# A change to a kernel

A Trainium2 kernel in raw Bass. Each change is traced through the code before it is run; then its result is given, and at the end why.

## The inputs

From the reference program:

~~~python
D_MODEL = 1024
BATCH = 1
SEQ = 1024
DEPTH = 1
DEC_BATCH = 8
DEC_SEQ = 1
PAST_LEN = 1024
PAGE_SIZE = 128
H_A = 4
DK_A = 32
DV_A = 64
GATE_RANK = 16
GATE_TAU = 16.0
GLA_CHUNK = 64
H_D = 12
DH_D = 64
DIL_CONFIGS = ((128, 1), (512, 4), (2048, 16))
MAX_WINDOW = 2048
N_BUCKETS = 32
MAX_DISTANCE = 2048
N_EXPERTS = 16
N_EXPERT_GROUPS = 4
TOP_K = 2
D_FF_EXPERT = 512
EPS = 1e-6
MIX_WIDTH = H_A * DV_A + H_D * DH_D
PROJ_SIZES = (H_A * DK_A, H_A * DK_A, H_A * DV_A, GATE_RANK, H_A * DV_A, H_D * DH_D, H_D * DH_D, H_D * DH_D)
D_IN = sum(PROJ_SIZES)
kernel_name = "hymba_gla_dilated_moe_step"
_drawn_inputs = setup_inputs
def setup_inputs(seed: int = 0) -> dict:
    key = jax.random.key(seed)
    ks = jax.random.split(key, 32)
    f32 = jnp.float32
    win = min(MAX_WINDOW, PAST_LEN)
    def nrm(k, shape, s):
        return jax.random.normal(k, shape, f32) * s
    return {
        "x_prompt": nrm(ks[0], (BATCH, SEQ, D_MODEL), 1.0),
        "x_sample": nrm(ks[1], (DEC_BATCH, DEC_SEQ, D_MODEL), 1.0),
        "state_gla": nrm(ks[2], (DEPTH, DEC_BATCH, H_A, DK_A, DV_A), 1.0),
        "cache_win_k": nrm(ks[3], (DEPTH, DEC_BATCH, win, H_D, DH_D), 1.0),
        "cache_win_v": nrm(ks[4], (DEPTH, DEC_BATCH, win, H_D, DH_D), 1.0),
        "c_prompt": nrm(ks[5], (BATCH, D_MODEL), 1.0),
        "c_sample": nrm(ks[6], (DEC_BATCH, D_MODEL), 1.0),
        "w_ada": nrm(ks[7], (DEPTH, D_MODEL, 6 * D_MODEL), 0.3 * D_MODEL ** -0.5),
        "b_ada": nrm(ks[8], (DEPTH, 6 * D_MODEL), 0.02),
        "norm1_g": 1.0 + nrm(ks[9], (DEPTH, D_MODEL), 0.02),
        "norm2_g": 1.0 + nrm(ks[10], (DEPTH, D_MODEL), 0.02),
        "w_in": nrm(ks[11], (DEPTH, D_MODEL, D_IN), D_MODEL ** -0.5),
        "w_gate_up": nrm(ks[12], (DEPTH, GATE_RANK, H_A * DK_A), GATE_RANK ** -0.5),
        "b_gate": nrm(ks[13], (DEPTH, H_A * DK_A), 0.1),
        "gla_norm_g": 1.0 + nrm(ks[14], (DEPTH, H_A * DV_A), 0.02),
        "w_o": nrm(ks[15], (DEPTH, MIX_WIDTH, D_MODEL), MIX_WIDTH ** -0.5),
        "rel_bias": nrm(ks[16], (N_BUCKETS, H_D), 0.5),
        "router_w": nrm(ks[17], (D_MODEL, N_EXPERTS), D_MODEL ** -0.5),
        "router_b": nrm(ks[18], (N_EXPERTS,), 0.01),
        "moe_w_gate": nrm(ks[19], (DEPTH, N_EXPERTS, D_MODEL, D_FF_EXPERT), D_MODEL ** -0.5),
        "moe_w_up": nrm(ks[20], (DEPTH, N_EXPERTS, D_MODEL, D_FF_EXPERT), D_MODEL ** -0.5),
        "moe_w_down": nrm(ks[21], (DEPTH, N_EXPERTS, D_FF_EXPERT, D_MODEL), D_FF_EXPERT ** -0.5),
        "final_norm_g": 1.0 + nrm(ks[22], (D_MODEL,), 0.02),
    }
def setup_inputs(seed=0):
    import zlib
    import numpy as np
    out = dict(_drawn_inputs(seed))
    spreads = {}
    factors = {'cache_win_k': 3.79,
     'cache_win_v': 3.056,
     'gla_norm_g': 38.232,
     'rel_bias': 3.68,
     'final_norm_g': 7.814,
     'norm2_g': 4.261}
    for name, (base, spread) in spreads.items():
        noise = np.random.default_rng([zlib.crc32(name.encode()), seed]).standard_normal(out[name].shape)
        drawn = base * np.exp(spread * noise) if base else spread * noise
        out[name] = __import__('jax').numpy.asarray(drawn.astype(out[name].dtype))
    for name, factor in factors.items():
        out[name] = (out[name] * factor).astype(out[name].dtype)
    return out
~~~

## The kernel

This version passes the check below. Parts that the changes do not touch are left out, as marked.

~~~python
import concourse.bass as bass
from concourse import mybir
from contextlib import ExitStack
F32 = mybir.dt.float32
F16 = mybir.dt.float16
I32 = mybir.dt.int32
U32 = mybir.dt.uint32
ALU = mybir.AluOpType
ACT = mybir.ActivationFunctionType
AX_X = mybir.AxisListType.X
P = 128
D = 1024
KC = D // P
S = 1024
NB = 8
PT = S // P
NT = PT + 1
TOK = S + NB
HA, DK, DV = 4, 32, 64
# ... lines 20 to 23 left out
QW = HD * DH
NE, NG, PG = 16, 4, 4
# ... lines 26 to 31 stand in the diff
GN = S + P - 1
CK = 256
NEG = -1e30
WS = 1024.0
# ... lines 36 to 46 left out
A_SMALL = (CONST_COLS + 31) // 32 * 32
A_MOD = A_SMALL + 1184
# ... lines 49 to 56 left out
A_STAGE = ARENA - 3 * PIECE
class Steps:
    def __init__(self, eng, sem):
        self.eng, self.sem, self.n, self.at, self.turn, self.per = eng, sem, 0, 0, None, 0
    def value(self):
        return self.n if self.turn is None else self.turn * self.per + self.n
    def done(self, ins, wait=True):
        ins.then_inc(self.sem, 1)
        self.n += 1
        if wait:
            self.eng.wait_ge(self.sem, self.value())
    def enter(self, turn, per):
        self.turn, self.per, self.at = turn, per, self.n
    def leave(self, turns):
        assert self.n - self.at == self.per, (self.n - self.at, self.per)
        self.turn = None
        self.n = self.at + turns * self.per
def build(nc, x_prompt, x_sample, state_gla, cache_win_k, cache_win_v, c_prompt, c_sample, w_ada, b_ada, norm1_g,
# ... lines 75 to 79 left out
    yp = y_prompt.rearrange("a s d -> (a s) d")
    ys = y_sample.rearrange("a s d -> (a s) d")
# ... lines 82 to 96 left out
    slot_rows = nc.dram_tensor("slot_rows", [SLOTS, D], F32, kind="Internal").ap()
    with ExitStack() as ctx:
        def sem(name):
            return ctx.enter_context(nc.semaphore(name))
        arena = ctx.enter_context(nc.sbuf_tensor("arena", [P, ARENA], F32))
        banks = ctx.enter_context(nc.psum_tensor("banks", [P, 8 * 512], F32))
        ids = ctx.enter_context(nc.sbuf_tensor("ids", [P, 2 * NT + NT + 2], U32))
        etab = ctx.enter_context(nc.sbuf_tensor("etab", [1, NE + 1], I32))
        gidx = ctx.enter_context(nc.sbuf_tensor("gidx", [P, 1], U32))
        def V(off, cols, rows=P):
            return arena[0:rows, off:off + cols]
        def C(name, rows=P):
            o, w = _cols[name]
            return V(A_CONST + o, w, rows)
        def bank(b, cols=512, rows=P, n=1):
            return banks[0:rows, 512 * b:512 * b + cols]
# ... lines 113 to 136 left out
        ss, rs = V(o_ss, NT * HA), V(o_rs, NT * HA)
        den, mx, nmx = V(o_den, 2 * PT), V(o_mx, 2), V(o_nmx, 2)
        rden = V(o_rden, 2 * PT)
        w12 = V(o_w12, 2 * NT)
        mod = V(A_MOD, 6 * D, 33)
        SH1, SC1, G1, SH2, SC2, G2 = range(6)
# ... lines 143 to 145 left out
        def modrow(i, rows=33):
            return mod[0:rows, i * D:(i + 1) * D]
        def rows_of(t):
            return P if t < PT else NB
# ... lines 150 to 219 left out
        xr = [V(a1 + s * D, D) for s in range(2)]; a1 += 2 * D
# ... lines 221 to 223 left out
        bcG1, bcA2, bcS2 = (V(a1 + i * D, D) for i in range(3)); a1 += 3 * D
# ... lines 225 to 232 left out
        sco, sel, msel, tA, tB, one1, one2, both = (R(RE) for _ in range(8))
# ... lines 234 to 241 left out
        X1 = V(A_X1, NT * D).rearrange("p (t n) -> p t n", t=NT)
        g2b = V(A_G2, D)
        m0 = A_MOE
        w_hi, w_lo = [], []
        for s in range(2):
# ... lines 247 to 252 stand in the diff
        assert m0 + 3 * FF <= A_STAGE
        stage = [V(A_STAGE + r * PIECE, PIECE) for r in range(3)]
        xg = V(A_MOD, D)
        xgTh = V(A_MOD + D, D // 2).bitcast(F16).rearrange("p (k n) -> p k n", k=KC)
# ... lines 257 to 272 stand in the diff
        cum_ps = sem("cum_ps"); edec_ok = sem("edec_ok"); scaled_ok = sem("scaled_ok"); gT_ps = sem("gT_ps")
        k2T_ok = sem("k2T_ok"); q4T_ok = sem("q4T_ok"); blk_ok = sem("blk_ok"); att_ps = sem("att_ps")
# ... lines 275 to 286 left out
        ohb_ok = sem("ohb_ok"); qb_ps = sem("qb_ps"); slog_ok = sem("slog_ok"); sprod = sem("sprod")
        selfd_ok = sem("selfd_ok"); slT_ps = sem("slT_ps"); smax_ok = sem("smax_ok"); sexp_ok = sem("sexp_ok")
# ... lines 289 to 307 stand in the diff
        @block.sync
        def _(sp):
# ... lines 310 to 314 left out
            def load_ada(j, s):
                sp.dma_start(wa[s], w_ada_v[:, :, bass.ds(j * 512, 512)]).then_inc(ada_in[s], 16)
                sp.dma_start(ba[s], b_ada[0:1, bass.ds(j * 512, 512)].partition_broadcast(33)).then_inc(ada_in[s], 16)
            for s in range(3):
                load_ada(s, s)
            sp.dma_start(nrm[:, 0:D], norm1_g[0:1, :].partition_broadcast(33)).then_inc(vec_in, 16)
            sp.dma_start(nrm[:, D:2 * D], norm2_g[0:1, :].partition_broadcast(33)).then_inc(vec_in, 16)
            sp.dma_start(gng, gla_norm_g[0:1, :].partition_broadcast(P)).then_inc(vec_in, 16)
            sp.dma_start(V(o_wgu, P, RANK), w_gate_up[0]).then_inc(vec_in, 16)
            sp.dma_start(arena[RANK:RANK + 1, o_wgu:o_wgu + P], b_gate[0:1, :]).then_inc(vec_in, 16)
            rb_v = router_b.rearrange("(a n) -> a n", a=1)
            sp.dma_start(V(o_rb, NE), rb_v.partition_broadcast(P)).then_inc(vec_in, 16)
            with sp.Fori(0, 3) as i:
                for s in range(3):
                    sp.wait_ge(ada_added, i * 3 + (s + 1))
                    sp.nop(nofuse=True)
                    load_ada(i * 3 + (s + 3), s)
            for t in range(NT):
                if t >= 2:
                    sp.wait_ge(hT_ps, t - 1)
                sp.dma_start(xt[t % 2][0:rows_of(t)], xp[t * P:(t + 1) * P] if t < PT else xs).then_inc(x_in[t % 2], 16)
# ... lines 336 to 350 left out
            def load_w(c):
                for g in range(3):
                    sp.dma_start(wP[:, :, g], w_pair[:, :, g, bass.ds(c * P, P)]).then_inc(wP_in, 16)
# ... lines 354 to 357 left out
            def pair_dmas(c, last, more):
                sp.wait_ge(qkv_ok, c * NT + NT)
                sp.nop(nofuse=True)
                sp.dma_start(kp_v[:, :, bass.ds(c * P, P)], qkv[:, 0:PT, 128:256]).then_inc(kv_out, 16)
                sp.dma_start(vp_v[:, :, bass.ds(c * P, P)], qkv[:, 0:PT, 256:384]).then_inc(kv_out, 16)
# ... lines 363 to 380 left out
            for h in range(2):
                sp.dma_start(slot_rows[NE * P:, 512 * h:512 * h + 512].rearrange("(t p) n -> p t n", p=P),
                             zeros.unsqueeze(1).broadcast_to([P, MT - NE, 512])).then_inc(rows_zero, 16)
# ... lines 384 to 388 left out
            sp.wait_ge(rows_zero, 32)
# ... lines 390 to 393 left out
            def load_cache(dst, src, b, s_in):
                sp.dma_start(dst[:, 0], src[b, 896:1024]).then_inc(s_in, 16)
                sp.dma_start(dst[0:96, 1], src[b, 512:896].rearrange("(n r) d -> n r d", r=4)[:, 0]).then_inc(s_in, 16)
                sp.dma_start(dst[96:128, 1], src[b, 0:512].rearrange("(n r) d -> n r d", r=16)[:, 0]).then_inc(s_in, 16)
# ... lines 398 to 405 left out
            def load_piece(e, p):
                if p < 4:
                    src = (wg_flat, wu_flat)[p // 2][bass.ds(e * D + (p % 2) * (D // 2), D // 2), :]
                else:
                    src = wd_flat[bass.ds(e * FF + (p % 2) * (FF // 2), FF // 2), :]
                n = FF if p < 4 else D
                sp.dma_start(stage[p % 3].rearrange("p (k n) -> p k n", n=n), src.rearrange("(k p) n -> p k n", p=P))\
                  .then_inc(piece_in[p % 3], 16)
            sp.dma_start(wO, w_o_v).then_inc(wO_in, 16)
# ... lines 415 to 454 stand in the diff
            stage_end(pool, 0)
# ... lines 456 to 461 left out
            def keep_values(c):
                pool.wait_ge(oT_ps, c + 1)
                pool.wait_ge(qkv_ok, c * NT + NT)
                pool.nop(nofuse=True)
                nc.gpsimd.tensor_copy(vcur, qkv[:, 0:PT, 256:384]).then_inc(v_ok, 1)
            with pool.Fori(0, PAIRS - 1) as c:
                keep_values(c)
# ... lines 469 to 480 stand in the diff
                n = rows_of(t)
                for j in range(2):
# ... lines 483 to 493 stand in the diff
                pool.wait_ge(gi_in, t * 16 + 16)
# ... lines 495 to 509 stand in the diff
            A = nc.scalar.activation
            eps = C("eps")
            act.wait_ge(const_in, 16)
            act.wait_ge(crow_in, 48)
            A(csig, crow, ACT.Exp, scale=-1.0).then_inc(neg_exp_c, 1)
            act.wait_ge(csT_ps, 1)
            A(csT.rearrange("p k m -> p (k m)"), bank(7, KC * 33), ACT.Copy).then_inc(csT_ok, 1)
            for t in range(NT):
# ... lines 518 to 524 stand in the diff
                    A(hTh[:, :, (t - 1) * P:t * P], banks[:, 512 * b:512 * b + 1024].rearrange("p (k n) -> p k n", k=KC),
                      ACT.Copy).then_inc(hT_hi, 1)
            act.wait_ge(hT_ps, NT)
            A(hTh[:, :, S:TOK], bank(2 * (PT % 2), KC * NB).rearrange("p (k n) -> p k n", k=KC), ACT.Copy).then_inc(hT_hi, 1)
            stage_end(act, 0)
            act.wait_ge(wG_in, 32)
            A(wGh, wG, ACT.Copy, scale=WS).then_inc(whi_ok, 1)
            for t in range(NT):
                n = rows_of(t)
                act.wait_ge(gproj_ps, t + 1)
                A(proj[0:n, t, 0:512], bank(4 + 2 * (t % 2), 512, n), ACT.Copy, scale=1.0 / WS).then_inc(gprojA, 1)
# ... lines 536 to 542 left out
            A(sT1, sT1, ACT.Ln, bias=C("one", NB)).then_inc(lnz_ok, 1)
            act.wait_ge(cum_ps, 1)
            ed = Steps(act, edec_ok)
            ed.done(A(E[0], banks[:, 0:D], ACT.Exp), wait=False)
            ed.done(A(E[1], banks[:, 0:D], ACT.Exp, scale=-1.0), wait=False)
            ed.done(A(E[2], banks[:, 1024:1024 + D], ACT.Exp), wait=False)
            ed.done(A(E[3], banks[:, 2048:2048 + D], ACT.Exp), wait=False)
            ed.done(A(eblast, bank(6, PT), ACT.Exp), wait=False)
            ed.done(A(sA, sL, ACT.Exp), wait=False)
            act.wait_ge(gT_ps, 1)
            A(k2T, banks[:, 0:D], ACT.Copy).then_inc(k2T_ok, 1)
            for t in range(PT):
# ... lines 555 to 557 left out
                A(attS[t % 2], bank(t % 2), ACT.Copy).then_inc(att_cp, 1)
                act.wait_ge(og_ps, t + 1)
                A(oG[:, t], bank(2 + t % 2, 256), ACT.Copy).then_inc(og_cp, 1)
            act.wait_ge(so_ps, 1)
            act.wait_ge(cleared, 5)
            A(oG[0:NB, PT], bank(0, 256, NB), ACT.Copy).then_inc(og_cp, 1)
# ... lines 564 to 567 left out
            A(rs, ss, ACT.Sqrt, scale=1.0 / DV, bias=eps).then_inc(ostd_ok, 1)
            A(tG, proj[:, :, 528:784], ACT.Exp, scale=-1.0).then_inc(rexp_ok, 1)
            act.wait_ge(ogT_ps, 1)
            for c in range(2):
                lk.done(A(mixT[:, c, 0:S], banks[:, 1024 * c:1024 * c + D], ACT.Copy), wait=False)
                lk.done(A(mixT[:, c, S:TOK], bank(4 + c, NB), ACT.Copy), wait=False)
# ... lines 574 to 579 left out
            def store_qkv(c, t, b):
                n = rows_of(t)
                act.wait_ge(qkv_ps, c * NT + (t + 1))
                A(qkv[0:n, t], bank(b, 384, n), ACT.Copy, scale=1.0 / WS).then_inc(qkv_ok, 1)
            def store_kT(c):
                act.wait_ge(qkT_ps, c + 1)
                A(kT, banks[:, 1024:2048], ACT.Copy).then_inc(kT_ok, 1)
            def attend(c, last):
                act.wait_ge(qkv_ok, c * NT + NT)
                qs_ = qkv[0:NB, PT].rearrange("p (g n) -> p g n", g=3)
                A(sqk[:, :, bass.ds(c * P, P)], qs_[:, 0:2], ACT.Copy).then_inc(sq_ok, 1)
                A(sqv[:, bass.ds(c * P, P)], qs_[:, 2], ACT.Copy).then_inc(sq_ok, 1)
                def exp_tile(a):
# ... lines 593 to 596 left out
                    A(pB[a % 2][:, 0:n], sB[a % 2][:, 0:n], ACT.Exp, bias=nmx[:, a % 2:a % 2 + 1],
                      accum_out=den[:, a:a + 1]).then_inc(p_ok, 1)
                exp_tile(0)
                for a in range(16):
# ... lines 601 to 606 left out
                    A(pTB[a % 2][:, 0:n], bank(4, n), ACT.Copy).then_inc(pt0_ok, 1)
# ... lines 608 to 620 left out
                A(mixT[:, bass.ds(c + 2, 1), 0:512].rearrange("p a (t n) -> p (a t) n", t=4),
                  bank(4).rearrange("p (t n) -> p t n", t=4)[:, :, ::-1], ACT.Copy).then_inc(pair_act, 1)
# ... lines 623 to 632 left out
            A(srow, srow, ACT.Exp, bias=V(o_stat + 1, 1, NB * HD), accum_out=V(o_stat + 2, 1, NB * HD)).then_inc(sexp_ok, 1)
            act.wait_ge(spT_ps, 1)
            lk.done(A(spT.rearrange("p c n -> p (c n)"), bank(6, 192), ACT.Copy), wait=False)
            A(pselfT, bank(7, NB * HD, NB), ACT.Copy).then_inc(spT_ok, 1)
# ... lines 637 to 645 stand in the diff
                w = n
                A(h2T[:, :, 0:w], banks[:, 2048:2048 + KC * w].rearrange("p (k n) -> p k n", k=KC), ACT.Copy).then_inc(h2T_ok, 1)
            act.wait_ge(lr_ps, NT)
# ... lines 649 to 667 stand in the diff
                A(hidTh.rearrange("p k n -> p (k n)"), bank(4), ACT.Copy).then_inc(hidT_hi, 1)
                high_rows(t + 1)
                split(2)
                split(3)
                act.wait_ge(y_ps, t + 1)
                act.wait_ge(yrow_out, t * 16 + 16)
                A(yM[:, 0:512], bank(5), ACT.Copy, scale=1.0 / WS).then_inc(yA_cp, 1)
                act.wait_ge(yA_cp, t + 2)
                act.wait_ge(yB_cp, t + 2)
                act.dma_start(slot_rows[bass.ds(t * P, P), :], yM).then_inc(yrow_out, 16)
                split(4)
                split(5)
            def expert(e, s, last):
                start = act.value_load(etab[0:1, bass.ds(e, 1)], min_val=0, max_val=MT - 1)
                end = act.value_load(etab[0:1, bass.ds(e + 1, 1)], min_val=1, max_val=MT)
                tile(start, (lambda p: None) if last else (lambda p: split_piece(e + 1, 1 - s, p)))
# ... lines 684 to 691 stand in the diff
                expert(i * 2 + 1, 1, False)
            expert(NE - 2, 0, False)
            expert(NE - 1, 1, True)
# ... lines 695 to 705 stand in the diff
            lk = Steps(dve, dve_link)
            cl = Steps(dve, cleared)
# ... lines 708 to 723 left out
            with dve.Fori(0, 4) as i:
                ad.enter(i, 3)
                for s in range(3):
                    dve.wait_ge(ada_ps, i * 3 + (s + 1))
                    ad.done(v.tensor_tensor(mod[:, bass.ds(i * 1536 + s * 512, 512)], bank(4 + s, 512, 33), ba[s], ALU.add), wait=False)
                ad.leave(4)
            dve.wait_ge(ada_added, 12)
            dve.wait_ge(vec_in, 96)
            mo = Steps(dve, mod_ok)
            mo.done(v.scalar_tensor_tensor(out=modrow(SC1), in0=modrow(SC1), scalar=1.0, in1=nrm[:, 0:D], op0=ALU.add, op1=ALU.mult))
            mo.done(v.scalar_tensor_tensor(out=modrow(SC2), in0=modrow(SC2), scalar=1.0, in1=nrm[:, D:2 * D], op0=ALU.add, op1=ALU.mult))
            def low_hT(t):
                n, b = rows_of(t), 2 * (t % 2)
                dve.wait_ge(hT_hi, t + 1)
                v.tensor_tensor(hTl[:, :, t * P:t * P + n], banks[:, 512 * b:512 * b + KC * n].rearrange("p (k n) -> p k n", k=KC),
                                hTh[:, :, t * P:t * P + n], ALU.subtract).then_inc(hT_ok, 1)
# ... lines 740 to 752 stand in the diff
            stage_end(dve, 0)
# ... lines 754 to 758 left out
            v.scalar_tensor_tensor(out=wGl, in0=wG, scalar=WS, in1=wGh, op0=ALU.mult, op1=ALU.subtract).then_inc(wlo_ok, 1)
            for t in range(NT):
                n = rows_of(t)
                dve.wait_ge(gproj_ps, t + 1)
                v.tensor_scalar(proj[0:n, t, 512:GW], bank(5 + 2 * (t % 2), GW - 512, n), 1.0 / WS, None, ALU.mult).then_inc(gprojB, 1)
# ... lines 764 to 907 left out
            v.tensor_tensor(selfd.rearrange("p (b h) -> p b h", b=NB), selfl.unsqueeze(1).broadcast_to([NB, NB, HD]),
                            C("diag8", NB).rearrange("p (b h) -> p b h", b=NB), ALU.mult).then_inc(selfd_ok, 1)
            for b in range(NB):
# ... lines 911 to 918 left out
                v.tensor_reduce(lg[:, :, HD * b:HD * b + HD], prod.rearrange("p (c h d) -> p c h d", c=2, h=HD), AX_X,
                                ALU.add).then_inc(slog_ok, 1)
            dve.wait_ge(slT_ps, 1)
            n = NB * HD
            lk.done(v.scalar_tensor_tensor(out=srow[:, 0:CK], in0=bank(4, CK, n), scalar=DH ** -0.5, in1=sbias[:, 0:CK],
                                           op0=ALU.mult, op1=ALU.add), wait=False)
# ... lines 925 to 932 left out
            v.tensor_tensor(pself, srow[:, CK:CK + 1].broadcast_to([n, NB]), C("seq8", n), ALU.mult).then_inc(sp_ok, 1)
# ... lines 934 to 938 left out
            for t in range(NT):
# ... lines 940 to 960 stand in the diff
            bcE = lambda a, k: a.unsqueeze(2).broadcast_to([P, a.shape[1], k])
            dve.wait_ge(rexp2, 2)
            lk.done(v.tensor_scalar(sco, sco, 1.0, None, ALU.add))
            lk.done(v.reciprocal(sco, sco))
            lk.done(v.tensor_tensor(v3(sel), v3(sco), V(o_rb, NE).unsqueeze(1).broadcast_to([P, NT, NE]), ALU.add))
            p6 = pair6.rearrange("p (g j) -> p g j", j=6)
            s4 = v4(sel)
            lk.done(v.tensor_tensor(p6[:, :, 0:3], s4[:, :, 0:3], s4[:, :, 1:4], ALU.add), wait=False)
            lk.done(v.tensor_tensor(p6[:, :, 3:5], s4[:, :, 0:2], s4[:, :, 2:4], ALU.add), wait=False)
# ... lines 970 to 1014 left out
            lk.done(v.tensor_tensor(cE, tE.unsqueeze(1).broadcast_to([P, NE, NE]), C("before").rearrange("p (e f) -> p e f", e=NE), ALU.mult))
# ... lines 1016 to 1020 left out
            for j, one in enumerate((one1, one2)):
                lk.done(v.tensor_tensor(tA, rank, one, ALU.mult))
                lk.done(v.tensor_reduce(sl[:, :, j:j + 1], v3(tA), AX_X, ALU.add))
            lk.done(v.tensor_copy(ids[:, 0:2 * NT], slotf))
            lk.done(v.tensor_copy(ids[:, 2 * NT:3 * NT], C("tokid")))
# ... lines 1026 to 1068 stand in the diff
                tile(start, (lambda p: None) if last else (lambda p: split_piece(e + 1, 1 - s, p)))
# ... lines 1070 to 1077 stand in the diff
                expert(i * 2 + 1, 1, False)
            expert(NE - 2, 0, False)
            expert(NE - 1, 1, True)
# ... lines 1081 to 1098 stand in the diff
            pe.wait_ge(const_in, 16)
            pe.wait_ge(crow_in, 48)
            pe.wait_ge(cleared, 2)
            pe.wait_ge(bias_ps, 1)
            oh, ohs = C("oh", 33), C("ohs", 33)
# ... lines 1104 to 1112 left out
            with pe.Fori(0, 4) as i:
# ... lines 1114 to 1116 left out
                        last = mm(bank(4 + s, 512, 33), csT[:, k], wa[s][:, k], start=(k == 0), stop=(k == KC - 1))
                    last.then_inc(ada_ps, 1)
# ... lines 1119 to 1125 stand in the diff
                for k in range(KC):
                    last = tr(banks[:, 512 * b + n * k:512 * b + n * k + n], xt[t % 2][0:n, k * P:(k + 1) * P], ident[0:n, 0:n])
                last.then_inc(hT_ps, 1)
            stage_end(pe, 0)
            def products(out, t, wh, wl, ks, first, last):
                n = rows_of(t)
# ... lines 1132 to 1155 left out
            pe.wait_ge(vec_in, 96)
# ... lines 1157 to 1310 left out
            mm(bank(5, 1, n), selfd, C("ones", NB)[:, 0:1], start=True, stop=True).then_inc(slT_ps, 1)
# ... lines 1312 to 1328 left out
            pe.wait_ge(wO_in, 32)
# ... lines 1330 to 1336 stand in the diff
                        last = mm(bank(b + h, 512, n), mixT[:, k, t * P:t * P + n], wO[:, k, 512 * h:512 * h + 512], start=(k == 0), stop=(k == KC - 1))
# ... lines 1338 to 1344 stand in the diff
                    last = tr(banks[:, 2048 + n * k:2048 + n * k + n], h2[t % 2][0:n, k * P:(k + 1) * P], ident[0:n, 0:n])
# ... lines 1346 to 1358 left out
            mm(bank(1, RE), C("ones"), both, start=True, stop=True).then_inc(rank_ps, 1)
# ... lines 1360 to 1374 left out
            def tile(t, s, e):
# ... lines 1376 to 1382 stand in the diff
                pe.wait_ge(hid_ok, t + 1)
                for k in range(4):
                    last = tr(bank(4)[:, k * P:(k + 1) * P], hid[:, k * P:(k + 1) * P], ident)
# ... lines 1386 to 1392 stand in the diff
                    last = pairs(bank(5 + h), hidTh, hidTl, lambda k: w_hi[s][2][:, k * D + h * 512:k * D + h * 512 + 512],
                                 lambda k: w_lo[s][2][:, k * D + h * 512:k * D + h * 512 + 512], range(4))
                last.then_inc(y_ps, 1)
            def expert(e, s):
                start = pe.value_load(etab[0:1, bass.ds(e, 1)], min_val=0, max_val=MT - 1)
                end = pe.value_load(etab[0:1, bass.ds(e + 1, 1)], min_val=1, max_val=MT)
                tile(start, s, e)
                with pe.If(end - start - 1):
                    with pe.Fori(start + 1, end) as t:
                        tile(t, s, None)
# ... lines 1403 to 1444 left out
    put("before", np.tile((np.arange(NE)[None, :] < np.arange(NE)[:, None]).reshape(1, -1), (P, 1)))
# ... lines 1446 to 1474 left out
~~~

## The check

Each version is built for the chip and then run in the instruction-level simulator with its race detector on. The run must end, and the outputs must be finite and agree with the reference within bounds. A version can fail by a data race, a semaphore race, a deadlock, NaN or inf, wrong values, a read of memory that it has not written, or a refusal by the build. The simulator fills memory that was never written with NaN and refuses most reads of bytes that still belong to an earlier tile.

## Change 1, to the kernel above

~~~diff
--- before.py
+++ after.py
@@ -26,6 +26,9 @@
 FF = 512
 MT = 2 * TOK // P + NE
 SLOTS = MT * P
+YS = 4
+DVE_PIECES = (0, 2, 3, 5)
+POOL_PIECES = (1, 4)
 PIECE = 2048
 EPS = 1e-6
 X_LOADS = ((NT + 1) // 2, NT // 2)
@@ -247,6 +250,7 @@
             for parts in (w_hi, w_lo):
                 parts.append([V(m0 + i * PIECE, PIECE).bitcast(F16) for i in range(3)])
                 m0 += 3 * PIECE
+        gmin = V(A_MOD + 4 * D, FF)
         sg, hid = V(m0, FF), V(m0 + FF, FF)
         hidTh = V(m0 + 2 * FF, FF // 2).bitcast(F16).rearrange("p (k n) -> p k n", k=4)
         hidTl = V(m0 + 2 * FF + FF // 2, FF // 2).bitcast(F16).rearrange("p (k n) -> p k n", k=4)
@@ -257,16 +261,17 @@
         xgTl = V(A_MOD + D + D // 2, D // 2).bitcast(F16).rearrange("p (k n) -> p k n", k=KC)
         yM = V(A_MOD + 2 * D, D)
         c0 = A_MOE
-        yA = [V(c0 + s * D, D) for s in range(2)]
-        yB = [V(c0 + (2 + s) * D, D) for s in range(2)]
-        fng = V(c0 + 4 * D, D)
-        sqj3 = V(c0 + 5 * D, D)
+        yA = [V(c0 + s * D, D) for s in range(YS)]
+        yB = [V(c0 + (YS + s) * D, D) for s in range(YS)]
+        sqj3 = V(c0 + 2 * YS * D, D)
+        fng = V(A_MOD + 3 * D, D)
         const_in = sem("const_in"); crow_in = sem("crow_in"); vec_in = sem("vec_in")
         cleared = sem("cleared"); neg_exp_c = sem("neg_exp_c"); silu_c = sem("silu_c"); csT_ps = sem("csT_ps")
         csT_ok = sem("csT_ok"); ada_in = [sem(f"ada_in{s}") for s in range(3)]; ada_ps = sem("ada_ps")
-        ada_added = sem("ada_added"); mod_ok = sem("mod_ok"); bc1_ok = sem("bc1_ok"); bc2_ok = sem("bc2_ok")
+        ada_added = sem("ada_added"); mod_ok = sem("mod_ok"); bc_ok = sem("bc_ok")
         bias_ps = sem("bias_ps"); bias_ok = sem("bias_ok")
-        x_in = [sem(f"x_in{s}") for s in range(2)]; x_ssq = sem("x_ssq"); h_ok = sem("h_ok"); hT_ps = sem("hT_ps")
+        x_in = [sem(f"x_in{s}") for s in range(2)]; rms_ok = sem("rms_ok"); norm_ok = sem("norm_ok");
+        hT_ps = sem("hT_ps")
         hT_ok = sem("hT_ok"); act_link = sem("act_link"); dve_link = sem("dve_link"); pool_link = sem("pool_link")
         wG_in = sem("wG_in"); gproj_ps = sem("gproj_ps"); gprojA = sem("gprojA"); gprojB = sem("gprojB")
         gl_ps = sem("gl_ps"); gl_ok = sem("gl_ok"); z_ps = sem("z_ps"); lnz_ok = sem("lnz_ok"); loga_ok = sem("loga_ok")
@@ -289,19 +294,24 @@
         sp_ok = sem("sp_ok"); spT_ps = sem("spT_ps"); spT_ok = sem("spT_ok"); sov_ps = sem("sov_ps")
         smix_ok = sem("smix_ok")
         wO_in = sem("wO_in")
-        op_ps = sem("op_ps"); x1_ok = sem("x1_ok"); x1_std = sem("x1_std"); h2_ok = sem("h2_ok")
+        op_ps = sem("op_ps"); res_ok = sem("res_ok")
         h2_out = [sem(f"h2_out{s}") for s in range(2)]; h2T_ps = sem("h2T_ps"); h2T_ok = sem("h2T_ok"); lr_ps = sem("lr_ps")
         rexp2 = sem("rexp2"); both_ok = sem("both_ok"); rank_ps = sem("rank_ps"); route_ok = sem("route_ok")
         zero_ok = sem("zero_ok"); st_zero = sem("st_zero"); st_out = sem("st_out")
         gi_in = sem("gi_in"); xg_in = sem("xg_in"); piece_in = [sem(f"piece_in{r}") for r in range(3)]
-        phi_ok = sem("phi_ok"); plo_ok = sem("plo_ok")
+        phi_ok = sem("phi_ok"); plo_dve = sem("plo_dve"); plo_pool = sem("plo_pool")
+        gabs_ok = sem("gabs_ok"); gln_ok = sem("gln_ok"); gsub_ok = sem("gsub_ok"); ya_sc = sem("ya_sc")
         xgT_ps = sem("xgT_ps"); xgT_hi = sem("xgT_hi"); xgT_ok = sem("xgT_ok"); g_ps = sem("g_ps"); u_ps = sem("u_ps")
         gexp_ok = sem("gexp_ok"); hid_ok = sem("hid_ok"); hidT_ps = sem("hidT_ps"); hidT_hi = sem("hidT_hi")
         hidT_ok = sem("hidT_ok"); y_ps = sem("y_ps"); yA_cp = sem("yA_cp"); yB_cp = sem("yB_cp"); yrow_out = sem("yrow_out")
-        ya_in = [sem(f"ya_in{s}") for s in range(2)]; mix_link = sem("mix_link"); rows_zero = sem("rows_zero"); x2_ok = sem("x2_ok"); x2_std = sem("x2_std")
-        y_ok = sem("y_ok"); y_out = [sem(f"y_out{s}") for s in range(2)]
+        ya_in = [sem(f"ya_in{s}") for s in range(YS)]; mix_link = sem("mix_link"); rows_zero = sem("rows_zero")
+        y_out = [sem(f"y_out{s}") for s in range(YS)]
         stage_done = sem("stage_done")
         block = ctx.enter_context(nc.Block())
+        def low_made(eng, e, p):
+            for done, mine in ((plo_dve, DVE_PIECES), (plo_pool, POOL_PIECES)):
+                if p in mine:
+                    eng.wait_ge(done, e * len(mine) + (mine.index(p) + 1))
         def stage_end(eng, i):
             eng.drain().then_inc(stage_done, 1)
             eng.wait_ge(stage_done, 5 * (i + 1))
@@ -415,40 +425,42 @@
             sp.dma_start(rw, router_w.rearrange("(k p) n -> p k n", p=P)).then_inc(wO_in, 16)
             for t in range(NT):
                 if t >= 2:
-                    sp.wait_ge(x1_ok, t - 1)
+                    sp.wait_ge(res_ok, t - 1)
                 sp.dma_start(xr[t % 2][0:rows_of(t)], xp[t * P:(t + 1) * P] if t < PT else xs).then_inc(x_in[t % 2], 16)
                 if t >= 1:
-                    sp.wait_ge(h2_ok, t)
+                    sp.wait_ge(norm_ok, NT + t)
                     sp.dma_start(h2_rows[(t - 1) * P:t * P], h2[(t - 1) % 2]).then_inc(h2_out[(t - 1) % 2], 16)
-            sp.wait_ge(h2_ok, NT)
+            sp.wait_ge(norm_ok, 2 * NT)
             sp.dma_start(h2_rows[S:TOK], h2[PT % 2][0:NB]).then_inc(h2_out[PT % 2], 16)
             for p in range(3):
                 load_piece(0, p)
+            sp.dma_start(fng, final_norm_g.rearrange("(a n) -> a n", a=1).partition_broadcast(P)).then_inc(vec_in, 16)
             sp.wait_ge(zero_ok, 1)
             sp.dma_start(slot_token.rearrange("(p n) a -> p (n a)", p=P), zero_i.bitcast(U32)).then_inc(st_zero, 16)
             sp.wait_ge(h2_out[0], 16 * ((NT + 1) // 2))
             sp.wait_ge(h2_out[1], 16 * (NT // 2))
             sp.wait_ge(st_zero, 16)
+            def load_next(e, p):
+                low_made(sp, e, p)
+                sp.nop(nofuse=True)
+                load_piece(e + (p + 3) // 6, (p + 3) % 6)
+            for p in range(6):
+                load_next(0, p)
             stage_end(sp, 4)
-            with sp.Fori(0, NE - 1) as e:
+            with sp.Fori(1, NE - 1) as e:
                 for p in range(6):
-                    sp.wait_ge(plo_ok, e * 6 + (p + 1))
-                    sp.nop(nofuse=True)
-                    load_piece(e + (p + 3) // 6, (p + 3) % 6)
-            for p in range(3, 6):
-                sp.wait_ge(plo_ok, (NE - 1) * 6 + p - 2)
-                load_piece(NE - 1, p)
+                    load_next(e, p)
+            for p in range(3):
+                load_next(NE - 1, p)
             stage_end(sp, 5)
-            sp.dma_start(fng, final_norm_g.rearrange("(a n) -> a n", a=1).partition_broadcast(P)).then_inc(vec_in, 16)
             for t in range(NT):
-                sp.wait_ge(y_ok, t + 1)
-                sp.dma_start(yp[t * P:(t + 1) * P] if t < PT else ys, yA[t % 2][0:rows_of(t)]).then_inc(y_out[t % 2], 16)
-            sp.wait_ge(y_out[0], 16 * ((NT + 1) // 2))
-            sp.wait_ge(y_out[1], 16 * (NT // 2))
+                sp.wait_ge(norm_ok, 2 * NT + t + 1)
+                sp.dma_start(yp[t * P:(t + 1) * P] if t < PT else ys, yA[t % YS][0:rows_of(t)]).then_inc(y_out[t % YS], 16)
+            for s in range(YS):
+                sp.wait_ge(y_out[s], 16 * ((NT - s + YS - 1) // YS))
         @block.gpsimd
         def _(pool):
-            pl = Steps(pool, pool_link)
-            bc = Steps(pool, bc1_ok)
+            bc = Steps(pool, bc_ok)
             pool.wait_ge(mod_ok, 2)
             bc.done(nc.gpsimd.partition_broadcast(bcA1, modrow(SC1)[32:33]), wait=False)
             bc.done(nc.gpsimd.partition_broadcast(bcS1, modrow(SH1)[32:33]), wait=False)
@@ -469,12 +481,21 @@
             keep_values(PAIRS - 1)
             stage_end(pool, 2)
             stage_end(pool, 3)
-            b2 = Steps(pool, bc2_ok)
-            b2.done(nc.gpsimd.partition_broadcast(bcG1, modrow(G1)[32:33]), wait=False)
-            b2.done(nc.gpsimd.partition_broadcast(bcA2, modrow(SC2)[32:33]), wait=False)
-            b2.done(nc.gpsimd.partition_broadcast(bcS2, modrow(SH2)[32:33]), wait=False)
-            b2.done(nc.gpsimd.partition_broadcast(g2b, modrow(G2)[32:33]), wait=False)
+            bc.done(nc.gpsimd.partition_broadcast(bcG1, modrow(G1)[32:33]), wait=False)
+            bc.done(nc.gpsimd.partition_broadcast(bcA2, modrow(SC2)[32:33]), wait=False)
+            bc.done(nc.gpsimd.partition_broadcast(bcS2, modrow(SH2)[32:33]), wait=False)
+            bc.done(nc.gpsimd.partition_broadcast(g2b, modrow(G2)[32:33]), wait=False)
             nc.gpsimd.memset(zero_i, 0.0).then_inc(zero_ok, 1)
+            def split_piece(e, s, p):
+                pool.wait_ge(phi_ok, e * 6 + (p + 1))
+                pool.nop(nofuse=True)
+                part = slice((p % 2) * PIECE, (p % 2 + 1) * PIECE)
+                nc.gpsimd.tensor_scalar(stage[p % 3], stage[p % 3], WS, None, ALU.mult).then_inc(pool_link, 1)
+                pool.wait_ge(pool_link, e * len(POOL_PIECES) + (POOL_PIECES.index(p) + 1))
+                pool.nop(nofuse=True)
+                nc.gpsimd.tensor_tensor(w_lo[s][p // 2][:, part], stage[p % 3], w_hi[s][p // 2][:, part],
+                                        ALU.subtract).then_inc(plo_pool, 1)
+            split_piece(0, 0, POOL_PIECES[0])
             pool.wait_ge(st_zero, 16)
             pool.wait_ge(route_ok, 1)
             for t in range(NT):
@@ -483,11 +504,11 @@
                     nc.gpsimd.indirect_dma_start(
                         slot_token, bass.IndirectOffsetOnAxis(ap=ids[0:n, 2 * t + j:2 * t + j + 1], axis=0),
                         ids[0:n, 2 * NT + t:2 * NT + t + 1], None).then_inc(st_out, 16)
+            split_piece(0, 0, POOL_PIECES[1])
             pool.wait_ge(st_out, 32 * NT)
             stage_end(pool, 4)
             pool.wait_ge(route_ok, 1)
-            tiles = pool.value_load(etab[0:1, NE:NE + 1], min_val=NE, max_val=MT)
-            with pool.Fori(0, tiles + 1) as t:
+            def gather(t):
                 pool.wait_ge(xgT_ps, t + 1)
                 pool.nop(nofuse=True)
                 pool.dma_start(gidx[:], slot_token[bass.ds(t * P, P), :]).then_inc(gi_in, 16)
@@ -495,15 +516,31 @@
                 pool.nop(nofuse=True)
                 nc.gpsimd.indirect_dma_start(
                     xg, None, h2_rows, bass.IndirectOffsetOnAxis(ap=gidx[:], axis=0)).then_inc(xg_in, 16)
+            def expert(e, s, last):
+                start = pool.value_load(etab[0:1, bass.ds(e, 1)], min_val=0, max_val=MT - 1)
+                end = pool.value_load(etab[0:1, bass.ds(e + 1, 1)], min_val=1, max_val=MT)
+                gather(start + 1)
+                if not last:
+                    for p in POOL_PIECES:
+                        split_piece(e + 1, 1 - s, p)
+                with pool.If(end - start - 1):
+                    with pool.Fori(start + 1, end) as t:
+                        gather(t + 1)
+            gather(0)
+            with pool.Fori(0, NE // 2 - 1) as i:
+                expert(i * 2, 0, False)
+                expert(i * 2 + 1, 1, False)
+            expert(NE - 2, 0, False)
+            expert(NE - 1, 1, True)
             stage_end(pool, 5)
             for t in range(NT):
                 n = rows_of(t)
-                if t >= 2:
-                    pool.wait_ge(y_out[t % 2], 16 * (t // 2))
+                if t >= YS:
+                    pool.wait_ge(y_out[t % YS], 16 * (t // YS))
                 for j, dst in ((0, yA), (1, yB)):
                     nc.gpsimd.indirect_dma_start(
-                        dst[t % 2][0:n], None, slot_rows,
-                        bass.IndirectOffsetOnAxis(ap=ids[0:n, 2 * t + j:2 * t + j + 1], axis=0)).then_inc(ya_in[t % 2], 16)
+                        dst[t % YS][0:n], None, slot_rows,
+                        bass.IndirectOffsetOnAxis(ap=ids[0:n, 2 * t + j:2 * t + j + 1], axis=0)).then_inc(ya_in[t % YS], 16)
         @block.scalar
         def _(act):
             lk = Steps(act, act_link)
@@ -518,7 +555,7 @@
                 n = rows_of(t)
                 act.wait_ge(x_in[t % 2], 16 * (t // 2 + 1))
                 lk.done(A(sqj[0:n], xt[t % 2][0:n], ACT.Square, accum_out=ss[0:n, t:t + 1]))
-                A(rs[0:n, t:t + 1], ss[0:n, t:t + 1], ACT.Sqrt, scale=1.0 / D, bias=eps[0:n]).then_inc(x_ssq, 1)
+                A(rs[0:n, t:t + 1], ss[0:n, t:t + 1], ACT.Sqrt, scale=1.0 / D, bias=eps[0:n]).then_inc(rms_ok, 1)
                 if t >= 1:
                     act.wait_ge(hT_ps, t)
                     b = 2 * ((t - 1) % 2)
@@ -637,9 +674,9 @@
             stage_end(act, 3)
             for t in range(NT):
                 n = rows_of(t)
-                act.wait_ge(x1_ok, t + 1)
+                act.wait_ge(res_ok, t + 1)
                 lk.done(A(sqj2[0:n], X1[0:n, t], ACT.Square, accum_out=ss[0:n, t:t + 1]))
-                A(rs[0:n, t:t + 1], ss[0:n, t:t + 1], ACT.Sqrt, scale=1.0 / D, bias=eps[0:n]).then_inc(x1_std, 1)
+                A(rs[0:n, t:t + 1], ss[0:n, t:t + 1], ACT.Sqrt, scale=1.0 / D, bias=eps[0:n]).then_inc(rms_ok, 1)
                 act.wait_ge(h2T_ps, t + 1)
                 if t >= 1:
                     act.wait_ge(lr_ps, t)
@@ -649,19 +686,27 @@
             A(sco[:, 0:PT * NE], bank(6, PT * NE), ACT.Exp, scale=-1.0).then_inc(rexp2, 1)
             act.wait_ge(cleared, 7)
             A(sco[0:NB, PT * NE:RE], bank(7, NE, NB), ACT.Exp, scale=-1.0).then_inc(rexp2, 1)
+            def split_piece(e, s, p):
+                act.wait_ge(piece_in[p % 3], e * 32 + 16 * (p // 3 + 1))
+                A(w_hi[s][p // 2][:, (p % 2) * PIECE:(p % 2 + 1) * PIECE], stage[p % 3], ACT.Copy, scale=WS).then_inc(phi_ok, 1)
+            for p in range(6):
+                split_piece(0, 0, p)
             stage_end(act, 4)
             nc.scalar.sem_inc(yA_cp, 1)
             nc.scalar.sem_inc(yrow_out, 16)
             act.wait_ge(route_ok, 1)
-            def split_piece(e, s, p):
-                act.wait_ge(piece_in[p % 3], e * 32 + 16 * (p // 3 + 1))
-                A(w_hi[s][p // 2][:, (p % 2) * PIECE:(p % 2 + 1) * PIECE], stage[p % 3], ACT.Copy, scale=WS).then_inc(phi_ok, 1)
             def high_rows(t):
                 act.wait_ge(xgT_ps, t + 2)
                 A(xgTh.rearrange("p k n -> p (k n)"), banks[:, 0:D], ACT.Copy).then_inc(xgT_hi, 1)
             def tile(t, split):
                 act.wait_ge(g_ps, t + 1)
-                A(sg, bank(2), ACT.Exp, scale=-1.0 / WS).then_inc(gexp_ok, 1)
+                gl = Steps(act, gabs_ok)
+                gl.enter(t, 2)
+                gl.done(A(sg, bank(2), ACT.Abs, scale=1.0 / WS))
+                gl.done(A(sg, sg, ACT.Exp, scale=-1.0))
+                A(sg, sg, ACT.Ln, bias=C("one")).then_inc(gln_ok, 1)
+                act.wait_ge(gsub_ok, t + 1)
+                A(sg, sg, ACT.Exp).then_inc(gexp_ok, 1)
                 split(0)
                 split(1)
                 act.wait_ge(hidT_ps, t + 2)
@@ -684,8 +729,6 @@
                 with act.If(end - start - 1):
                     with act.Fori(start + 1, end) as t:
                         tile(t, lambda p: None)
-            for p in range(6):
-                split_piece(0, 0, p)
             high_rows(0)
             with act.Fori(0, NE // 2 - 1) as i:
                 expert(i * 2, 0, False)
@@ -695,11 +738,19 @@
             act.wait_ge(yrow_out, act.value_load(etab[0:1, NE:NE + 1], min_val=NE, max_val=MT) * 16 + 16)
             act.nop(nofuse=True)
             stage_end(act, 5)
-            for t in range(NT):
-                n = rows_of(t)
-                act.wait_ge(x2_ok, t + 1)
-                lk.done(A(sqj3[0:n], X1[0:n, t], ACT.Square, accum_out=ss[0:n, t:t + 1]))
-                A(rs[0:n, t:t + 1], ss[0:n, t:t + 1], ACT.Sqrt, scale=1.0 / D, bias=eps[0:n]).then_inc(x2_std, 1)
+            for t in range(NT + 1):
+                if t < NT:
+                    n = rows_of(t)
+                    act.wait_ge(ya_in[t % YS], 32 * (t // YS + 1))
+                    ya = yA[t % YS][0:n]
+                    A(ya, ya, ACT.Copy, scale=w12[0:n, 2 * t:2 * t + 1]).then_inc(ya_sc, 1)
+                if t == 0:
+                    continue
+                u = t - 1
+                n = rows_of(u)
+                act.wait_ge(res_ok, NT + t)
+                lk.done(A(sqj3[0:n], X1[0:n, u], ACT.Square, accum_out=ss[0:n, u:u + 1]))
+                A(rs[0:n, u:u + 1], ss[0:n, u:u + 1], ACT.Sqrt, scale=1.0 / D, bias=eps[0:n]).then_inc(rms_ok, 1)
         @block.vector
         def _(dve):
             v = nc.vector
@@ -740,13 +791,13 @@
             for t in range(NT):
                 n = rows_of(t)
                 x = xt[t % 2][0:n]
-                dve.wait_ge(x_ssq, t + 1)
+                dve.wait_ge(rms_ok, t + 1)
                 lk.done(v.reciprocal(rs[0:n, t:t + 1], rs[0:n, t:t + 1]))
                 if t == 0:
-                    dve.wait_ge(bc1_ok, 2)
+                    dve.wait_ge(bc_ok, 2)
                 ga, sh = (bcA1, bcS1) if t < PT else (modrow(SC1, NB), modrow(SH1, NB))
                 lk.done(v.scalar_tensor_tensor(out=x, in0=x, scalar=rs[0:n, t:t + 1], in1=ga, op0=ALU.mult, op1=ALU.mult))
-                v.tensor_tensor(x, x, sh, ALU.add).then_inc(h_ok, 1)
+                v.tensor_tensor(x, x, sh, ALU.add).then_inc(norm_ok, 1)
                 if t >= 1:
                     low_hT(t - 1)
             low_hT(PT)
@@ -940,21 +991,21 @@
                 n = rows_of(t)
                 dve.wait_ge(op_ps, t + 1)
                 if t == 0:
-                    dve.wait_ge(bc2_ok, 4)
+                    dve.wait_ge(bc_ok, 6)
                 dve.wait_ge(x_in[t % 2], 16 * (X_LOADS[t % 2] + t // 2 + 1))
                 g, ga, sh = (bcG1, bcA2, bcS2) if t < PT else (modrow(G1, NB), modrow(SC2, NB), modrow(SH2, NB))
                 b = 2 * (t % 2)
                 lk.done(v.tensor_tensor(X1[0:n, t], banks[0:n, 512 * b:512 * b + D], g, ALU.mult))
-                v.tensor_tensor(X1[0:n, t], X1[0:n, t], xr[t % 2][0:n], ALU.add).then_inc(x1_ok, 1)
-                dve.wait_ge(x1_std, t + 1)
+                v.tensor_tensor(X1[0:n, t], X1[0:n, t], xr[t % 2][0:n], ALU.add).then_inc(res_ok, 1)
+                dve.wait_ge(rms_ok, NT + t + 1)
                 lk.done(v.reciprocal(rs[0:n, t:t + 1], rs[0:n, t:t + 1]))
                 if t >= 2:
                     dve.wait_ge(h2_out[t % 2], 16 * (t // 2))
                     dve.wait_ge(h2T_ps, t - 1)
                 h = h2[t % 2][0:n]
                 lk.done(v.scalar_tensor_tensor(out=h, in0=X1[0:n, t], scalar=rs[0:n, t:t + 1], in1=ga, op0=ALU.mult, op1=ALU.mult))
-                v.tensor_tensor(h, h, sh, ALU.add).then_inc(h2_ok, 1)
-                dve.wait_ge(h2_ok, t + 1)
+                v.tensor_tensor(h, h, sh, ALU.add).then_inc(norm_ok, 1)
+                dve.wait_ge(norm_ok, NT + t + 1)
             cl.done(v.memset(sco[:, PT * NE:RE], 1.0), wait=False)
             v4 = lambda a: a.rearrange("p (t g e) -> p (t g) e", t=NT, g=NG)
             v3 = lambda a: a.rearrange("p (t e) -> p t e", t=NT)
@@ -1026,43 +1077,45 @@
             lk.done(v.tensor_copy(etab[0:1, 0:NE], offE[0:1]))
             lk.done(v.tensor_tensor(offE, offE, tE, ALU.add))
             v.tensor_copy(etab[0:1, NE:NE + 1], offE[0:1, NE - 1:NE]).then_inc(route_ok, 1)
+            def split_piece(e, s, p):
+                dve.wait_ge(phi_ok, e * 6 + (p + 1))
+                part = slice((p % 2) * PIECE, (p % 2 + 1) * PIECE)
+                v.scalar_tensor_tensor(out=w_lo[s][p // 2][:, part], in0=stage[p % 3], scalar=WS,
+                                       in1=w_hi[s][p // 2][:, part], op0=ALU.mult, op1=ALU.subtract).then_inc(plo_dve, 1)
+            for p in DVE_PIECES:
+                split_piece(0, 0, p)
             stage_end(dve, 4)
             nc.vector.sem_inc(yB_cp, 1)
             dve.wait_ge(route_ok, 1)
             first_link = lk.n
-            def split_piece(e, s, p):
-                dve.wait_ge(phi_ok, e * 6 + (p + 1))
-                part = slice((p % 2) * PIECE, (p % 2 + 1) * PIECE)
-                v.scalar_tensor_tensor(out=w_lo[s][p // 2][:, part], in0=stage[p % 3], scalar=WS,
-                                       in1=w_hi[s][p // 2][:, part], op0=ALU.mult, op1=ALU.subtract).then_inc(plo_ok, 1)
             def low_rows(t):
                 dve.wait_ge(xgT_hi, t + 1)
                 v.tensor_tensor(xgTl.rearrange("p k n -> p (k n)"), banks[:, 0:D], xgTh.rearrange("p k n -> p (k n)"),
                                 ALU.subtract).then_inc(xgT_ok, 1)
             def tile(t, split):
                 lk.n = first_link
-                lk.enter(t, 3)
+                lk.enter(t, 2)
+                dve.wait_ge(g_ps, t + 1)
+                lk.done(v.tensor_scalar(gmin, bank(2), 0.0, 1.0 / WS, ALU.min, ALU.mult))
+                dve.wait_ge(gln_ok, t + 1)
+                v.tensor_tensor(sg, gmin, sg, ALU.subtract).then_inc(gsub_ok, 1)
                 dve.wait_ge(gexp_ok, t + 1)
-                lk.done(v.tensor_scalar(sg, sg, 1.0, None, ALU.add))
-                lk.done(v.reciprocal(sg, sg))
                 lk.done(v.tensor_tensor(sg, sg, bank(2), ALU.mult))
-                split(0)
                 dve.wait_ge(u_ps, t + 1)
                 dve.wait_ge(hidT_ps, t + 1)
                 v.scalar_tensor_tensor(out=hid, in0=sg, scalar=1.0 / (WS * WS), in1=bank(3), op0=ALU.mult,
                                        op1=ALU.mult).then_inc(hid_ok, 1)
-                split(1)
+                split(DVE_PIECES[0])
                 dve.wait_ge(hidT_hi, t + 1)
                 v.tensor_tensor(hidTl.rearrange("p k n -> p (k n)"), bank(4), hidTh.rearrange("p k n -> p (k n)"),
                                 ALU.subtract).then_inc(hidT_ok, 1)
                 low_rows(t + 1)
-                split(2)
-                split(3)
+                split(DVE_PIECES[1])
+                split(DVE_PIECES[2])
                 dve.wait_ge(y_ps, t + 1)
                 dve.wait_ge(yrow_out, t * 16 + 16)
                 v.tensor_scalar(yM[:, 512:D], bank(6), 1.0 / WS, None, ALU.mult).then_inc(yB_cp, 1)
-                split(4)
-                split(5)
+                split(DVE_PIECES[3])
             def expert(e, s, last):
                 start = dve.value_load(etab[0:1, bass.ds(e, 1)], min_val=0, max_val=MT - 1)
                 end = dve.value_load(etab[0:1, bass.ds(e + 1, 1)], min_val=1, max_val=MT)
@@ -1070,8 +1123,6 @@
                 with dve.If(end - start - 1):
                     with dve.Fori(start + 1, end) as t:
                         tile(t, lambda p: None)
-            for p in range(6):
-                split_piece(0, 0, p)
             low_rows(0)
             with dve.Fori(0, NE // 2 - 1) as i:
                 expert(i * 2, 0, False)
@@ -1081,18 +1132,23 @@
             stage_end(dve, 5)
             lk = Steps(dve, mix_link)
             dve.wait_ge(vec_in, 112)
-            for t in range(NT):
-                n = rows_of(t)
-                ya, yb = yA[t % 2][0:n], yB[t % 2][0:n]
-                dve.wait_ge(ya_in[t % 2], 32 * (t // 2 + 1))
-                lk.done(v.tensor_scalar(ya, ya, w12[0:n, 2 * t:2 * t + 1], None, ALU.mult))
-                lk.done(v.scalar_tensor_tensor(out=ya, in0=yb, scalar=w12[0:n, 2 * t + 1:2 * t + 2], in1=ya, op0=ALU.mult, op1=ALU.add))
-                lk.done(v.tensor_tensor(ya, ya, g2b if t < PT else modrow(G2, NB), ALU.mult))
-                v.tensor_tensor(X1[0:n, t], X1[0:n, t], ya, ALU.add).then_inc(x2_ok, 1)
-                dve.wait_ge(x2_std, t + 1)
-                lk.done(v.reciprocal(rs[0:n, t:t + 1], rs[0:n, t:t + 1]))
-                v.scalar_tensor_tensor(out=ya, in0=X1[0:n, t], scalar=rs[0:n, t:t + 1], in1=fng[0:n], op0=ALU.mult,
-                                       op1=ALU.mult).then_inc(y_ok, 1)
+            for t in range(NT + 1):
+                if t < NT:
+                    n = rows_of(t)
+                    ya, yb = yA[t % YS][0:n], yB[t % YS][0:n]
+                    dve.wait_ge(ya_sc, t + 1)
+                    dve.wait_ge(ya_in[t % YS], 32 * (t // YS + 1))
+                    lk.done(v.scalar_tensor_tensor(out=ya, in0=yb, scalar=w12[0:n, 2 * t + 1:2 * t + 2], in1=ya, op0=ALU.mult, op1=ALU.add))
+                    lk.done(v.tensor_tensor(ya, ya, g2b if t < PT else modrow(G2, NB), ALU.mult))
+                    v.tensor_tensor(X1[0:n, t], X1[0:n, t], ya, ALU.add).then_inc(res_ok, 1)
+                if t == 0:
+                    continue
+                u = t - 1
+                n = rows_of(u)
+                dve.wait_ge(rms_ok, 2 * NT + t)
+                lk.done(v.reciprocal(rs[0:n, u:u + 1], rs[0:n, u:u + 1]))
+                v.scalar_tensor_tensor(out=yA[u % YS][0:n], in0=X1[0:n, u], scalar=rs[0:n, u:u + 1], in1=fng[0:n],
+                                       op0=ALU.mult, op1=ALU.mult).then_inc(norm_ok, 1)
         @block.tensor
         def _(pe):
             mm, tr = nc.tensor.matmul, nc.tensor.transpose
@@ -1119,7 +1175,7 @@
             pe.wait_ge(bias_ok, 3)
             for t in range(NT):
                 n = rows_of(t)
-                pe.wait_ge(h_ok, t + 1)
+                pe.wait_ge(norm_ok, t + 1)
                 if t >= 2:
                     pe.wait_ge(hT_ok, t - 1)
                 b = 2 * (t % 2)
@@ -1330,7 +1386,7 @@
             def project(t):
                 n = rows_of(t)
                 if t >= 2:
-                    pe.wait_ge(x1_ok, t - 1)
+                    pe.wait_ge(res_ok, t - 1)
                 b = 2 * (t % 2)
                 for h in range(2):
                     for k in range(KC):
@@ -1338,7 +1394,7 @@
                 last.then_inc(op_ps, 1)
             def route(t):
                 n = rows_of(t)
-                pe.wait_ge(h2_ok, t + 1)
+                pe.wait_ge(norm_ok, NT + t + 1)
                 if t >= 1:
                     pe.wait_ge(h2T_ok, t)
                 for k in range(KC):
@@ -1376,7 +1432,8 @@
                 pe.wait_ge(xgT_ok, t + 1)
                 for i, (b, sig) in enumerate(((2, g_ps), (3, u_ps))):
                     if e is not None:
-                        pe.wait_ge(plo_ok, e * 6 + (2 * i + 2))
+                        low_made(pe, e, 2 * i)
+                        low_made(pe, e, 2 * i + 1)
                     pairs(bank(b), xgTh, xgTl, lambda k: w_hi[s][i][:, k * FF:(k + 1) * FF],
                           lambda k: w_lo[s][i][:, k * FF:(k + 1) * FF], range(KC)).then_inc(sig, 1)
                 rows_T(t + 1)
@@ -1386,7 +1443,8 @@
                 last.then_inc(hidT_ps, 1)
                 pe.wait_ge(hidT_ok, t + 1)
                 if e is not None:
-                    pe.wait_ge(plo_ok, e * 6 + 6)
+                    low_made(pe, e, 4)
+                    low_made(pe, e, 5)
                 pe.wait_ge(yA_cp, t + 1)
                 pe.wait_ge(yB_cp, t + 1)
                 for h in range(2):
~~~

### Trace

1. The hunks in order.
- Constants: `YS`, `DVE_PIECES` (0,2,3,5), `POOL_PIECES` (1,4).
- Layout: `gmin` at A_MOD+4D (512 words), four-deep `yA`/`yB`, `sqj3` at c0+8D, `fng` at A_MOD+3D.
- Semaphores: `bc_ok`, `rms_ok`, `norm_ok` and `res_ok` merge older ones; `plo_dve`/`plo_pool`, `gabs_ok`, `gln_ok`, `gsub_ok` and `ya_sc` are new; helper `low_made`.
- Sync: merged waits, `fng` loaded in stage 4, loads for expert 0 moved into stage 4, `y_out[4]`.
- Pool: splits of pieces 1 and 4, gathers arranged per expert, four-slot final gather.
- Scalar: expert 0 splits in stage 4; Abs, Exp, Ln, Exp on `sg`; scaled `yA` in the tail.
- Vector: renamed waits, four splits, `gmin`, pipelined tail.
- Tensor: renamed waits, `low_made`.

2. Merged counts, NT=9. `rms_ok` is raised only by scalar: 1..9, 10..18, 19..27. Vector waits `t + 1`, `NT + t + 1`, then `2 * NT + t` for u=t-1, so 19 for u=0 and 27 for u=8. `norm_ok` is raised only by vector. Sync waits 18 before storing the last `h2`, then 19..27. `res_ok` gives 1..9, then scalar waits `NT + t`: 10 for u=0, 18 for u=8. `bc_ok` reaches 2, then 6, and vector waits 6. One engine raises each one, so no foreign increment can meet a wait.

3. Does `fng` or `gmin` overwrite a live mod row? `fng` is row 3 (SH2) and `gmin` is half of row 4 (SC2). Pool broadcasts of both finish by `bc_ok` 6. The last vector read is tile 8, before `norm_ok` 18, which sync awaits before `fng`. `gmin` comes after stage 4. The later `modrow(G2, NB)` is row 5 and is untouched. `yM` ends at 3D. `vec_in` becomes 112, matching `dve.wait_ge(vec_in, 112)`.

4. Piece flow for expert 0. Sync loads pieces 0,1,2. Scalar raises `phi_ok` 1,2,3, then waits `piece_in[0]` 32 for piece 3. Sync loads it at `load_next(0, 0)` after `plo_dve` 1. Vector makes that after routing, and routing waits on nothing from the splits. Pool makes piece 1 after phi 2, then waits `route_ok`, scatters, and makes piece 4. Sync's `load_next(0, 1)` needs `plo_pool` 1 and loads piece 4, so scalar reaches phi 5. Sync's p=2 waits `plo_dve` 2 and loads piece 5. Sync's p=3..5 load expert 1's pieces 0..2. No cycle.

5. Middle expert e=7. Sync waits `plo_dve` 28+1..4 and `plo_pool` 14+1..2. While processing expert 6, pool calls `split_piece(7, 1, p)` with `pool_link` 15 and 16. The in-place scale of `stage` follows `phi_ok`, so scalar has read it, and the subtract waits on the link. Expert 15: sync's e=14 loads its pieces 0..2 and `range(3)` loads its pieces 3..5. Each staging slot has one load in flight.

6. Can pool starve the tensor engine? Pool issues `gather(start + 1)` before the splits, so `rows_T(start + 1)` has its input. Split 4 waits phi at the end of tile `start`. Scalar reaches it after `y_ps`, which needs expert e's pieces, already low. The following `gather(start + 2)` comes afterwards, when the tensor engine needs it. Gathers number 0 and 1..tiles, `tiles + 1` as before. The overwritten slot 1-s was last read by expert e-1's matmuls; scalar's `phi_ok` follows a `g_ps` wait, and matmuls complete in order. Closed.

7. Early writes of `w_hi[0]`/`w_lo[0]` in stage 4. These take 12288 words from A_MOE. Do routing tiles, `zero_i` or `h2` lie there? Scalar writes after `lr_ps`, so the matmul operands are consumed, but vector still uses `sco` and the rest, and the last `h2` store may be in flight. The addresses (lines 49 to 56, 150 to 234) are left out, so this cannot be decided.

8. SiLU arithmetic. `gmin` = min(g,0)/WS. `sg` becomes |g|/WS, exp(-|g|/WS), ln(1+exp(-|g|/WS)). The difference is log sigmoid and its Exp is sigmoid. The multiply by bank 2 and 1/(WS*WS) restore scale. All exponents are at most 0, so there is no overflow. `gabs_ok` values are 2t+1 and 2t+2. `lk.enter(t, 2)` matches two linked operations.

9. PSUM access in the new tile. Scalar issues:
`act.wait_ge(g_ps, t + 1)` then `gl.done(A(sg, bank(2), ACT.Abs, scale=1.0 / WS))`.
Vector issues:
`dve.wait_ge(g_ps, t + 1)` then `lk.done(v.tensor_scalar(gmin, bank(2), 0.0, 1.0 / WS, ALU.min, ALU.mult))`.
At t=0 both wait for 1; at t=5 both wait for 6. Is either read ordered behind the other? The next link from scalar is `dve.wait_ge(gln_ok, t + 1)`, which stands after vector's read. The link back, `gsub_ok`, is awaited after scalar's read. Nothing orders the pair.

10. Do two reads matter? Both cover all 512 columns and all four quadrants of bank 2. The Trainium skill's PSUM page states that accesses from two different engines to one bank and quadrant collide, ScalarE read with VectorE read included, with an error and mostly wrong data; bank 2 must be guarded by semaphore. The old code ordered this: scalar's Exp raised `gexp_ok` before vector touched bank 2. The other printed pairs keep that care: `hT_hi` orders the high copy before the low, `hidT_hi` does so for bank 4, and `yM` reads banks 5 and 6 on different engines.

11. Can timing separate them? Scalar may lag in `high_rows` or `split(4)`, `split(5)` of the tile before, and vector in `DVE_PIECES[3]`. That lag is not an order. For t=0, both engines have only initial row work, released by one chain, and both then sit on `g_ps` 1. Starting together is the expected case.

12. `sg` and `gmin` reuse. Scalar's Abs of tile t+1 follows `g_ps`, which follows `hid_ok` of tile t, so vector has read `sg`. `gmin` is rewritten after `gsub_ok` reached scalar and `gexp_ok` returned. Both are ordered.

13. Tail. Pool waits `y_out[t % 4]` from t=4: 16 for t=4..7, 32 for t=8. Sync's final waits are 48, 32, 32, 32, matching 3, 2, 2, 2 tiles. Scalar scales `yA` after `ya_in` 32*(t//4+1), and vector waits `ya_sc`. `yB` is read before the `norm_ok` that leads to its slot's `y_out`. `gmin` and `fng` do not touch `yA`, `yB` or `sqj3`. Clean.

14. Weighing. Counts, piece flow and tail hold. The fault met first is in the first expert tile: unordered scalar and vector reads of bank 2, present every tile. The stage 4 overlap stays open and would also show as a race. The doubt is whether the check reports a collision of two reads. The forecast is a race on PSUM bank 2.

Verdict before the run: it fails with a data race (chance of passing: 42 in 100).

### Result

The version failed with a data race.

~~~text
PsumBankConflict: PSUM bank conflict (core 0): Activation READ(banks) and the earlier DVE READ(banks) both use PSUM bank 2, partitions 0-31, and nothing orders them: the earlier instruction is DVE instruction #854 and engine Activation is only synchronized with DVE instructions through #853.
Prior Instruction I-3496 : DVE TensorScalarPtr wait:S[g_ps]>=R[DVE_tmp_3493] out=[dt.float32@arena_set+8128:[[53120, 128], [1, 512]]] in=[dt.float32@banks_set+1024:[[4096, 128], [1, 512]], 0, 0.0009765625] op0=AluOpType.min reverse0=False op1=AluOpType.mult reverse1=False apply_transpose=False is_tensor_scalar_addr=False is_scalar_tensor_tensor=False is_tensor_tensor_scan=False negate_second_output=False  update:S[dve_link]++1
Current Instruction I-1688 : ACT Activation wait:S[g_ps]>=R[Activation_tmp_1685] out=[dt.float32@arena_set+44992:[[53120, 128], [1, 512]]] in=[dt.float32@banks_set+1024:[[4096, 128], [1, 512]], 0, 0.0009765625, 0] func=ActivationFunctionType.Abs  update:S[gabs_ok]++1
~~~

## Trying a fix

Steps 9 to 11 already found this fault. The earlier instruction, DVE #854 (`TensorScalarPtr`), is the `gmin` read of `bank(2)`; Activation's `Abs` reads it too, yet is synchronized only through DVE #853. Both wait on `g_ps`. A repair must order them; `gabs_ok` already marks `Abs` complete at 2t+1.

~~~diff
--- before.py
+++ after.py
@@ -1096,5 +1096,5 @@
                 lk.n = first_link
                 lk.enter(t, 2)
-                dve.wait_ge(g_ps, t + 1)
+                dve.wait_ge(gabs_ok, t * 2 + 1)
                 lk.done(v.tensor_scalar(gmin, bank(2), 0.0, 1.0 / WS, ALU.min, ALU.mult))
                 dve.wait_ge(gln_ok, t + 1)
~~~

`Abs` follows `g_ps`, so waiting for its count 2t+1 orders vector behind both the matmuls and the scalar read. The second increment, 2t+2, comes after scalar's own wait on the first, so it cannot race with this wait. `Abs` needs nothing from vector in that tile, so no cycle arises. The remaining risk is a fault hidden behind this one, in later expert tiles or in the tail, whose printed counts close. Chance of passing: 86 in 100.

The patched version passed the check.

The run confirms that waiting for `gabs_ok` at `t * 2 + 1` closes the bank 2 conflict and that the rest passes the check; the patched version was not run on a chip. The patch cures the fault: the program's order changes. It gives up only the overlap of the two bank 2 reads, which is not allowed anyway. The replaced `g_ps` wait is still implied, because the Abs waits on it.

## Why change 1 failed

The deciding rule is in the Trainium skill's PSUM page: two engines must not access one bank and quadrant together, reads against reads included. The page measures an error status and mostly wrong data for such reads, so a chip would be harmed when they coincide (this kernel not run there). Before the change, Vector first touched bank 2 after `gexp_ok`, which Scalar raised on completing its read.

The trace in hindsight. The forecast was right. Step 9 decided it, and step 10 supplied the read-against-read rule. One detail of step 11 is false: Scalar cannot still be in `high_rows` of the tile before when `g_ps` rises for the next tile, because that product waits on `xgT_ok`, which Vector raises only after the `xgT_hi` of that same `high_rows` call. The lag in `split(4)` and `split(5)` remains possible, so the conclusion of step 11 stands. Step 7 also says too broadly that the matmul operands are consumed after `lr_ps`: the rank matmul still reads `both` later. The result settles step 14's doubt: the check does report two colliding reads. Step 7 rested on left-out addresses. The patched version keeps those stage 4 writes unchanged and passed, so the simulator found no race in them. Step 4's claim that routing waits on nothing from the splits also rests partly on left-out lines, though the passing run shows no deadlock. Step 11's simultaneous start is an expectation, which the message does not time.

To carry over. When a change adds a second engine's read of a PSUM bank and quadrant that another engine also reads, check that the completion of one read is ordered, directly or through other waits, before the other read starts; a wait on the matmul shared by both orders neither against the other.
